# A change to a kernel

A Trainium2 kernel in Tile for eight cores. Each change is traced through the code before it is run; then its result is given, and at the end why.

## The inputs

From the reference program:

~~~python
D_MODEL = 2048
BATCH = 1
SEQ = 256
DEPTH = 2
HEAD_DIM = 64
N_Q_HEADS = 16
N_KV_HEADS = 4
GQA_GROUP = N_Q_HEADS // N_KV_HEADS
ATTN_WIDTH = N_Q_HEADS * HEAD_DIM
KV_WIDTH = N_KV_HEADS * HEAD_DIM
WINDOW = 128
BLOCK = 128
SSM_WIDTH = D_MODEL // 2
SSM_GROUP_CH = 16
SSM_GROUPS = SSM_WIDTH // SSM_GROUP_CH
SSM_STATE = 64
DT_MIN = 1e-3
DT_MAX = 1e-1
D_FF = -(-8 * D_MODEL // (3 * 256)) * 256
OFF_Q = 0
OFF_K = OFF_Q + ATTN_WIDTH
OFF_V = OFF_K + KV_WIDTH
OFF_U = OFF_V + KV_WIDTH
OFF_G = OFF_U + SSM_WIDTH
IN_WIDTH = OFF_G + 2 * D_MODEL
RMS_EPS = 1e-6
kernel_name = "hybrid_swa_sink_s5_gated_block"
~~~

The reference program's inputs, by name, type and shape, before any split over the cores:

~~~text
x: bfloat16 [1, 256, 2048]
norm_mix_g: bfloat16 [2, 2048]
w_in: bfloat16 [2, 2048, 6656]
gate_bias: bfloat16 [2, 4096]
q_norm_g: bfloat16 [2, 64]
k_norm_g: bfloat16 [2, 64]
attn_sinks: bfloat16 [2, 16]
ssm_lambda_re: bfloat16 [2, 64, 64]
ssm_lambda_im: bfloat16 [2, 64, 64]
ssm_log_dt: bfloat16 [2, 64]
ssm_b_re: bfloat16 [2, 64, 64, 16]
ssm_b_im: bfloat16 [2, 64, 64, 16]
ssm_c_re: bfloat16 [2, 64, 16, 64]
ssm_c_im: bfloat16 [2, 64, 16, 64]
ssm_d: bfloat16 [2, 1024]
ssm_glu_w: bfloat16 [2, 1024, 1024]
ssm_glu_b: bfloat16 [2, 1024]
w_attn_branch: bfloat16 [2, 1024, 2048]
w_ssm_branch: bfloat16 [2, 1024, 2048]
w_out: bfloat16 [2, 2048, 2048]
norm_ffn_g: bfloat16 [2, 2048]
w_ffn_in: bfloat16 [2, 2048, 11264]
w_ffn_out: bfloat16 [2, 5632, 2048]
~~~

## The kernel

This version passes the check below. Parts that the changes do not touch are left out, as marked.

~~~python
import contextlib
import math
import numpy as np
import ml_dtypes
import concourse.bass as bass
from concourse import mybir
F32 = mybir.dt.float32
BF = mybir.dt.bfloat16
HF = mybir.dt.float16
I32 = mybir.dt.int32
ALU = mybir.AluOpType
AF = mybir.ActivationFunctionType
AX = mybir.AxisListType
ALL8 = ("core_a", "core_b", "hbm")
GROUPS = [list(range(8))]
EPS = 1e-6
# ... lines 17 to 44 left out
def _consts():
    p = np.arange(128)
    t = np.arange(256)
    tv = np.broadcast_to(np.arange(128, dtype=np.float32), (128, 128))
    tm = np.broadcast_to((np.arange(128) > 0).astype(np.float32), (128, 128))
    rowmask = (p[:, None] // 32 == np.arange(4)[None]).astype(np.float32)
    parity = ((p[:, None] // 16) % 2 == np.arange(2)[None]).astype(np.float32)
    half = (p[:, None] // 64 == np.arange(2)[None]).astype(np.float32)
    dist = (p[:, None] - (t[None] - 128)).astype(np.float32)
# ... lines 54 to 62 left out
def kernel(tc, ins, outs):
    nc = tc.nc
    V, S, G, PE, SY = nc.vector, nc.scalar, nc.gpsimd, nc.tensor, nc.sync
    out = outs[0]
    cf, cb, csl = _consts()
    d_f = nc.inline_tensor(cf, name="c_f32")
    d_b = nc.inline_tensor(cb, name="c_bf16")
    d_sl = nc.inline_tensor(csl, name="c_slopes")
    NF = cf.shape[1]
    es = contextlib.ExitStack()
    with es:
        cpool = es.enter_context(tc.tile_pool(name="const", bufs=1))
        wpool = es.enter_context(tc.tile_pool(name="wts", bufs=1))
        apool = es.enter_context(tc.tile_pool(name="acts", bufs=1))
        ps_mm = es.enter_context(tc.psum_pool(name="psmm", bufs=5))
        ps_sm = es.enter_context(tc.psum_pool(name="pssm", bufs=3))
        pid = SY.partition_id()
        pid_g = G.partition_id()
        def ct(shape, dt, name):
            return cpool.tile(shape, dt, name=name)
        def at(shape, dt, tag, bufs):
            return apool.tile(shape, dt, name=tag, tag=tag, bufs=bufs)
        def mmps():
            return ps_mm.tile([128, 512], F32, name="mm", tag="mm")
        def smps(shape, dt):
# ... lines 88 to 93 stand in the diff
        cbt = ct([128, 640], BF, "cbt")
        SY.dma_start(out=cbt[:], in_=d_b[:, :])
        ident = cbt[:, 0:128]
        ident16 = ct([128, 128], HF, "ident16")
        V.tensor_copy(ident16[:], ident)
        ident32 = ct([128, 128], F32, "ident32")
        V.tensor_copy(ident32[:], ident)
        cmask = cbt[:, 128:640].rearrange("p (j c) -> p j c", j=4)
        W = [dict(), dict()]
        wq = []
        DEPTH_Q = 3
        def wdma(dst, src):
            i = SY.dma_start(out=dst, in_=src)
            if len(wq) >= DEPTH_Q:
                tc.add_manual_dep(i.ins, wq[-DEPTH_Q].ins.name,
                                  mybir.DependencyInfo(mybir.DependencyClass.Sync, mybir.DependencyReason.DATA),
                                  reason="weight queue depth")
            wq.append(i)
        def load_uv(l):
            wi = ins["w_in"][l].rearrange("(k p) c -> p k c", p=128)
            wA = W[l]["A"] = wpool.tile([128, 16, 192], BF, name="wA")
            for ks in (slice(0, 8), slice(8, 16)):
                wdma(wA[:, ks, 0:128], wi[:, ks, bass.ds(pid * 128 + 1536, 128)])
                wdma(wA[:, ks, 128:192], wi[:, ks, bass.ds((pid // 2) * 64 + 1280, 64)])
        def load_qk(l):
            wi = ins["w_in"][l].rearrange("(k p) c -> p k c", p=128)
            wQ = W[l]["Q"] = wpool.tile([128, 16, 192], BF, name="wQ")
            for ks in (slice(0, 8), slice(8, 16)):
                wdma(wQ[:, ks, 0:128], wi[:, ks, bass.ds(pid * 128, 128)])
                wdma(wQ[:, ks, 128:192], wi[:, ks, bass.ds((pid // 2) * 64 + 1024, 64)])
        def load_glu(l):
            gl = W[l]["glu"] = wpool.tile([128, 8, 128], BF, name="wglu")
            wdma(gl[:], ins["ssm_glu_w"][l].rearrange("(k p) c -> p k c", p=128))
        def load_gates(l):
            wi = ins["w_in"][l].rearrange("(k p) c -> p k c", p=128)
            wG = W[l]["G"] = wpool.tile([128, 16, 512], BF, name="wG")
            for ks in (slice(0, 8), slice(8, 16)):
                for a in range(2):
                    wdma(wG[:, ks, a * 256:a * 256 + 256], wi[:, ks, bass.ds(pid * 256 + 2560 + 2048 * a, 256)])
        def load_branch(l):
            for nm, src in (("ab", "w_attn_branch"), ("sb", "w_ssm_branch")):
                t = W[l][nm] = wpool.tile([128, 8, 256], BF, name="w" + nm)
                wdma(t[:], ins[src][l].rearrange("(k p) c -> p k c", p=128))
            t = W[l]["out"] = wpool.tile([128, 16, 256], BF, name="wout")
            for ks in (slice(0, 8), slice(8, 16)):
                wdma(t[:, ks], ins["w_out"][l].rearrange("(k p) c -> p k c", p=128)[:, ks])
        def load_ffn(l):
            wf = ins["w_ffn_in"][l].rearrange("(k p) c -> p k c", p=128)
            ch = W[l]["f"] = []
            for ci, (c0, cw) in enumerate(((0, 256), (256, 256), (512, 192))):
                halves = []
                for q in range(2):
                    t = wpool.tile([128, 8, 2, cw], BF, name=f"wf{ci}{q}")
                    for a in range(2):
                        wdma(t[:, :, a, :], wf[:, 8 * q:8 * q + 8, bass.ds(pid * FF + DFF * a + c0, cw)])
                    halves.append(t)
                ch.append(halves)
            wo = ins["w_ffn_out"][l]
            fo = W[l]["fo"] = []
            for k0, kn in ((0, 2), (2, 2), (4, 1)):
                t = wpool.tile([128, kn, 2048], BF, name=f"wfo{k0}")
                wdma(t[:], wo[128 * k0:128 * (k0 + kn)].rearrange("(k p) c -> p k c", p=128))
                fo += [t[:, i] for i in range(kn)]
# ... lines 157 to 163 stand in the diff
        gnf = ct([128, 2, 2, 2], F32, "gnf")
        V.tensor_copy(gnf[:], gn[:])
        xres = [ct([128, 256], F32, f"xres{h}") for h in range(2)]
        for h in range(2):
            V.tensor_copy(xres[h][:], xb_in[:, h])
        def bcast(stream, dst, src, **kw):
            with tc.collective(replica_groups=GROUPS, shared_outs=[dst], sems=1, stream=stream) as cc:
                inc = cc.remote_dma_broadcast_einops(dst, src, remote_sem=cc.sems[0], **kw)
                cc.wait_inc(cc.sems[0], inc if isinstance(inc, int) else 16, acquire=[dst])
        XG = {}
        XL = {}
        def send_x(h, which, l):
            pay = at([128, 258], HF, f"pay{h}", 1)
            junk = at([128, 256], HF, "junk", 1)
            sp = at([128, 1], F32, "sp", 2)
            S.activation(junk[:], xres[h][:], AF.Square, accum_out=sp[:])
            V.tensor_scalar(sp[:], sp[:], 1.0 / 2048.0, EPS / 8.0, ALU.mult, ALU.add)
            pb = pay[:, 256:258].bitcast(BF)
            V.tensor_copy(pb[:, 0:1], sp[:])
            V.tensor_tensor(pb[:, 1:2], sp[:], pb[:, 0:1], ALU.subtract)
            tp = smps([128, 2, 128], F32)
            for f in range(2):
                PE.transpose(tp[:, f], xres[h][:, 128 * f:128 * f + 128], ident32[:])
# ... lines 187 to 202 stand in the diff
            xm = at([128, n], F32, tag + "_x", 2)
            yi = y[:].bitcast(I32)
            V.tensor_scalar(yi, x[:].bitcast(I32), 1, None, ALU.logical_shift_right)
            V.tensor_scalar(xm[:], x[:], -0.5, None, ALU.mult)
            V.tensor_scalar(yi, yi, -1.0, 1597463007.0, ALU.mult, ALU.add)
            for _ in range(3):
                if n == 1:
                    V.scalar_tensor_tensor(t[:], y[:], xm[:], y[:], ALU.mult, ALU.mult)
                else:
                    V.tensor_tensor(t[:], y[:], y[:], ALU.mult)
                    V.tensor_tensor(t[:], t[:], xm[:], ALU.mult)
                V.scalar_tensor_tensor(y[:], t[:], 1.5, y[:], ALU.add, ALU.mult)
            return y
        def rstd_of(h, tag):
            xg = XG[h]
            ss = at([128, 1], F32, f"ss{h}", 2)
            V.tensor_reduce(ss[:], xg[:, :, 256:258].bitcast(BF), AX.XY, ALU.add)
# ... lines 220 to 251 stand in the diff
        pv = ct([128, 4, 2], BF, "pv")
        G.dma_start(out=pv[:, 0], in_=ins["ssm_d"][:, :].rearrange("l c -> c l"))
        G.dma_start(out=pv[:, 1], in_=ins["ssm_glu_b"][:, :].rearrange("l c -> c l"))
        for g in range(2):
            G.dma_start(out=pv[64 * g:64 * g + 64, 2], in_=ins["q_norm_g"][:, :].rearrange("l d -> d l"))
            G.dma_start(out=pv[64 * g:64 * g + 64, 3], in_=ins["k_norm_g"][:, :].rearrange("l d -> d l"))
        sk = ct([128, 2, 2], BF, "sk")
        G.dma_start(out=sk[:], in_=ins["attn_sinks"][:, :].unsqueeze(0).to_broadcast([128, 2, 2]))
        gbias = ct([128, 2, 2, 256], BF, "gbias")
        for a in range(2):
            G.dma_start(out=gbias[:, :, a, :],
# ... lines 263 to 268 stand in the diff
        lr = lamf[:, 0].rearrange("p l j -> p (l j)")
        li = lamf[:, 1].rearrange("p l j -> p (l j)")
        ld = lamf[:, 2].rearrange("p l j -> p (l j)")
        def pt(name):
            return ct([128, 8], F32, name)
        dtt, mag, f0, sn, sh = pt("dtt"), pt("mag"), pt("f0"), pt("sn"), pt("sh")
        t0, t1, t2, t3, fr, fi = pt("t0"), pt("t1"), pt("t2"), pt("t3"), pt("fr"), pt("fi")
        S.activation(dtt[:], ld, AF.Exp)
        V.tensor_tensor(t0[:], lr, dtt[:], ALU.mult)
        S.activation(mag[:], t0[:], AF.Exp)
        V.tensor_tensor(t1[:], li, dtt[:], ALU.mult)
        V.tensor_scalar(t1[:], t1[:], INV2PI, None, ALU.mult)
        V.tensor_scalar(t2[:], t1[:], MAGIC, MAGIC, ALU.add, ALU.subtract)
        V.tensor_tensor(f0[:], t1[:], t2[:], ALU.subtract)
        S.activation(sn[:], f0[:], AF.Sin, scale=TWO_PI)
        S.activation(sh[:], f0[:], AF.Sin, scale=PI_)
        mc, ms_ = pt("mc"), pt("ms128")
        def frac(dst, tmp, src):
            V.tensor_scalar(tmp, src, MAGIC, MAGIC, ALU.add, ALU.subtract)
            V.tensor_tensor(dst, src, tmp, ALU.subtract)
        def rot128():
            V.tensor_scalar(t1[:], f0[:], 128.0, None, ALU.mult)
            frac(t1[:], t2[:], t1[:])
            S.activation(ms_[:], t1[:], AF.Sin, scale=TWO_PI)
            S.activation(mc[:], t1[:], AF.Sin, scale=PI_)
            V.tensor_tensor(mc[:], mc[:], mc[:], ALU.mult)
            V.tensor_scalar(mc[:], mc[:], -2.0, 1.0, ALU.mult, ALU.add)
            V.tensor_tensor(mc[:], mc[:], mag[:], ALU.mult)
            V.tensor_tensor(ms_[:], ms_[:], mag[:], ALU.mult)
        def tables(l):
            F = at([128, 4, 128], F32, "m1", 1)
            N = at([128, 4, 128], F32, "m2", 1)
            for j in range(4):
                V.tensor_scalar(F[:, j], tv, f0[:, 4 * l + j:4 * l + j + 1], None, ALU.mult)
            frac(F[:], N[:], F[:])
            sinT = ct([128, 4, 128], BF, f"sinT{l}")
            cosT = ct([128, 4, 128], BF, f"cosT{l}")
            S.activation(N[:], F[:], AF.Sin, scale=PI_)
            S.activation(sinT[:], F[:], AF.Sin, scale=TWO_PI)
            S.activation(N[:], N[:], AF.Square)
            V.tensor_scalar(cosT[:], N[:], -2.0, 1.0, ALU.mult, ALU.add)
            P[l]["sin"], P[l]["cos"] = sinT, cosT
        def coeffs():
# ... lines 312 to 328 left out
        pvf = ct([128, 4, 2], F32, "pvf")
        kg8 = ct([128, 2], F32, "kg8")
        nsk = ct([128, 2, 2], F32, "nsk")
        bias = ct([128, 2, 256], F32, "bias")
        hgb = ct([128, 2], F32, "hgb")
        def misc_prep():
            V.tensor_copy(pvf[:], pv[:])
            V.tensor_scalar(kg8[:], pvf[:, 3], 8.0, None, ALU.mult)
            V.tensor_scalar(nsk[:], sk[:], -1.0, None, ALU.mult)
            for h in range(2):
                V.scalar_tensor_tensor(bias[:, h], dist, slope[:, h:h + 1], maskb, ALU.mult, ALU.add)
            V.tensor_scalar(hgb[:], pvf[:, 1], 0.5, None, ALU.mult)
        def layer_prep(l):
# ... lines 342 to 366 left out
            for ri in range(2):
                tp = smps([128, 128], BF)
                PE.transpose(tp[:], bbp[:, ri].rearrange("p j h -> p (j h)"), ident)
                bt = at([128, 4, 128], BF, f"BT{ri}", 1)
                V.tensor_tensor(bt[:], tp[:].unsqueeze(1).to_broadcast([128, 4, 128]),
                                rowmask.unsqueeze(2).to_broadcast([128, 4, 128]), ALU.mult)
                p["BT"].append(bt)
            cts = []
            for ri in range(2):
                cp = at([128, 2, 64], BF, "cp", 2)
                for g in range(2):
                    V.tensor_scalar(cp[:, g], cc_in[:, ri, l], parity[:, g:g + 1], None, ALU.mult)
                tp = smps([128, 128], BF)
                PE.transpose(tp[:], cp[:].rearrange("p g q -> p (g q)"), ident)
                for sgn in ((1.0, -1.0) if ri == 0 else (-1.0,)):
                    c = at([128, 4, 128], BF, f"CT{ri}{int(sgn > 0)}", 1)
                    V.scalar_tensor_tensor(c[:], tp[:].unsqueeze(1).to_broadcast([128, 4, 128]), sgn, cmask,
                                           ALU.mult, ALU.mult)
                    cts.append(c)
            p["Cr"], p["nCr"], p["nCi"] = cts
            dd = at([128, 128], BF, "dd", 1)
            V.tensor_scalar(dd[:], ident, pvf[:, 0, l:l + 1], None, ALU.mult)
            p["D"] = dd
        vpad = [[ct([128, 192], HF, f"vpad{b}_{q}") for b in range(2)] for q in range(2)]
# ... lines 391 to 502 stand in the diff
                for j in range(4):
                    PE.matmul(bp[:, j], p["BT"][ri][:, j], uT[:], start=True, stop=True)
                S.activation(bu[:, ri], bp[:], AF.Copy)
            m1 = at([128, 2, 4, 128], BF, "m1", 1)
            m2 = at([128, 2, 4, 128], BF, "m2", 1)
            for ri in range(2):
                V.tensor_tensor(m1[:, ri], bu[:, ri], p["cos"][:], ALU.mult)
                V.tensor_tensor(m2[:, ri], bu[:, ri], p["sin"][:], ALU.mult)
            bp_ = at([128, 2, 4, 128], BF, "bprime", 1)
            V.tensor_tensor(bp_[:, 0], m1[:, 0], m2[:, 1], ALU.add)
            V.tensor_tensor(bp_[:, 1], m1[:, 1], m2[:, 0], ALU.subtract)
            if h == 1:
                c2 = CARRY[l]
                V.tensor_tensor(bp_[:, :, :, 0], bp_[:, :, :, 0], c2[:], ALU.add)
            w = at([128, 2, 4, 128], BF, "wscan", 1)
# ... lines 518 to 523 stand in the diff
                sl = slice(4 * l, 4 * l + 4)
                V.tensor_tensor(c2[:], w[:, :, :, 127], mc[:, sl].unsqueeze(1).to_broadcast([128, 2, 4]), ALU.mult)
# ... lines 526 to 536 stand in the diff
                for j in range(4):
                    PE.matmul(y[:], cm[:, j], src[:, j], start=False, stop=(cm is p["nCr"] and j == 3))
            q = at([128, 128], F32, "gq", 1)
            S.activation(q[:], y[:], AF.Square)
            V.tensor_scalar(q[:], q[:], 0.044715, 1.0, ALU.mult, ALU.add)
            V.tensor_tensor(q[:], q[:], y[:], ALU.mult)
# ... lines 543 to 648 stand in the diff
                        lhs, rhs = actT5[h][:, n // 2], w5[:, 512 * (n % 2):512 * (n % 2) + 512]
                    PE.matmul(ps[:], lhs, rhs, start=(k == 0), stop=(k == 5))
                dst = src[:, 2 * n:2 * n + 2].rearrange("p s c -> p (s c)")
                if n % 2 == 0:
# ... lines 653 to 696 stand in the diff
~~~

## The check

Each version is built for the chip and then run in the instruction-level simulator with its race detector on. The run must end, and the outputs must be finite and agree with the reference within bounds. A version can fail by a data race, a semaphore race, a deadlock, NaN or inf, wrong values, a read of memory that it has not written, or a refusal by the build. The simulator fills memory that was never written with NaN and refuses most reads of bytes that still belong to an earlier tile. Tile gives a tile its slot at its first write; tiles of one tag take their slots in the order in which the code first writes them, while other ready work may be reordered; a deadlock over slots is found when the kernel is built.

## Change 1, to the kernel above

~~~diff
--- before.py
+++ after.py
@@ -88,6 +88,8 @@
             return ps_sm.tile(shape, dt, name="sm", tag="sm")
         xb_in = at([128, 2, 256], BF, "tg0", 1)
         SY.dma_start(out=xb_in[:], in_=ins["x"][0].rearrange("(h p) c -> p h c", p=128))
+        warm = ct([128, 1], F32, "warm")
+        V.memset(warm[:], 0.0)
         gn = ct([128, 2, 2, 2], BF, "gn")
         SY.dma_start(out=gn[:, 0], in_=ins["norm_mix_g"][:, :].rearrange("l (f p) -> p l f", p=128))
         SY.dma_start(out=gn[:, 1], in_=ins["norm_ffn_g"][:, :].rearrange("l (f p) -> p l f", p=128))
@@ -157,7 +159,24 @@
             fo5 = W[l]["fo5"] = wpool.tile([128, 1024], BF, name="wfo5")
             for a in range(2):
                 wdma(fo5[64 * a:64 * a + 64, :], wo[640:704, 1024 * a:1024 * a + 1024])
+        S.activation(warm[:], warm[:], AF.Square)
         load_uv(0)
+        cfa = at([128, 640], F32, "fsrc", 1)
+        SY.dma_start(out=cfa[:], in_=d_f[:, 0:640])
+        tv, dist, maskb = cfa[:, 0:128], cfa[:, 128:384], cfa[:, 384:640]
+        cft = ct([128, NF - 640], F32, "cft")
+        SY.dma_start(out=cft[:], in_=d_f[:, 640:NF])
+        o = 0
+        tm = cft[:, o:o + 128]; o += 128
+        rowmask = cft[:, o:o + 4]; o += 4
+        parity = cft[:, o:o + 2]; o += 2
+        halfm = cft[:, o:o + 2]; o += 2
+        lam = ct([128, 3, 2, 4], BF, "lam")
+        S.dma_start(out=lam[:, 0], in_=ins["ssm_lambda_re"][:, :, :].rearrange("l (j g) p -> (g p) l j", g=2))
+        S.dma_start(out=lam[:, 1], in_=ins["ssm_lambda_im"][:, :, :].rearrange("l (j g) p -> (g p) l j", g=2))
+        ldt = ins["ssm_log_dt"][:, :].rearrange("l (j g) -> g l j", g=2)
+        for g in range(2):
+            S.dma_start(out=lam[64 * g:64 * g + 64, 2], in_=ldt[g].unsqueeze(0).to_broadcast([64, 2, 4]))
         actT5 = [ct([128, 2, 128], HF, f"actT5_{h}") for h in range(2)]
         for h in range(2):
             G.memset(actT5[h][:], 0.0)
@@ -187,16 +206,20 @@
             V.tensor_scalar(pay[:, 0:128], tp[:, 0], gnf[:, which, l, 0:1], None, ALU.mult)
             S.activation(pay[:, 128:256], tp[:, 1], AF.Copy, scale=gnf[:, which, l, 1:2])
             xg = at([128, 8, 258], HF, f"xg{h}", 1)
-            bcast(f"s{h}", xg[:], pay[:], repeat="R p c -> S p R c")
-            XG[h] = xg
-            if which == 0:
-                lo = at([128, 256], HF, "lo", 1)
+            if which == 1:
+                bcast(f"x{h}", xg[:], pay[:], repeat="R p c -> S p R c")
+            else:
+                lo = at([128, 256], HF, f"lo{h}", 1)
                 for f in range(2):
                     V.scalar_tensor_tensor(lo[:, 128 * f:128 * f + 128], tp[:, f], gnf[:, which, l, f:f + 1],
                                            pay[:, 128 * f:128 * f + 128], ALU.mult, ALU.subtract)
                 xl = at([128, 8, 256], HF, f"big{h}", 1)
-                bcast(f"s{h}", xl[:], lo[:], repeat="R p c -> S p R c")
+                with tc.collective(replica_groups=GROUPS, shared_outs=[xg[:], xl[:]], sems=2, stream=f"x{h}") as cc:
+                    for sem, dst, src in ((cc.sems[0], xg, pay), (cc.sems[1], xl, lo)):
+                        cc.remote_dma_broadcast_einops(dst[:], src[:], remote_sem=sem, repeat="R p c -> S p R c")
+                        cc.wait_inc(sem, 16, acquire=[dst[:]])
                 XL[h] = xl
+            XG[h] = xg
         def rsqrt(x, n, tag):
             y = at([128, n], F32, tag, 2)
             t = at([128, n], F32, tag + "_t", 2)
@@ -220,32 +243,14 @@
             return rsqrt(ss, 1, f"{tag}{h}")
         def xstat(h, k):
             return XG[h][:, k // 2, (k % 2) * 128:(k % 2) * 128 + 128]
+        es.enter_context(tc.manual_schedule(engines={mybir.EngineType.PE}))
         for h in range(2):
             send_x(h, 0, 0)
         load_qk(0)
         load_glu(0)
-        load_gates(0)
-        load_branch(0)
-        load_ffn(0)
-        cfa = at([128, 640], F32, "fsrc", 1)
-        G.dma_start(out=cfa[:], in_=d_f[:, 0:640])
-        tv, dist, maskb = cfa[:, 0:128], cfa[:, 128:384], cfa[:, 384:640]
-        cft = ct([128, NF - 640], F32, "cft")
-        G.dma_start(out=cft[:], in_=d_f[:, 640:NF])
-        o = 0
-        tm = cft[:, o:o + 128]; o += 128
-        rowmask = cft[:, o:o + 4]; o += 4
-        parity = cft[:, o:o + 2]; o += 2
-        halfm = cft[:, o:o + 2]; o += 2
-        lam = ct([128, 3, 2, 4], BF, "lam")
-        G.dma_start(out=lam[:, 0], in_=ins["ssm_lambda_re"][:, :, :].rearrange("l (j g) p -> (g p) l j", g=2))
-        G.dma_start(out=lam[:, 1], in_=ins["ssm_lambda_im"][:, :, :].rearrange("l (j g) p -> (g p) l j", g=2))
-        ldt = ins["ssm_log_dt"][:, :].rearrange("l (j g) -> g l j", g=2)
-        for g in range(2):
-            G.dma_start(out=lam[64 * g:64 * g + 64, 2], in_=ldt[g].unsqueeze(0).to_broadcast([64, 2, 4]))
         bb_in = ct([128, 2, 2, 4, 16], BF, "bb_in")
-        G.dma_start(out=bb_in[:, 0], in_=ins["ssm_b_re"][:, :, :, :].rearrange("l (j g) p h -> (g p) l j h", g=2))
-        G.dma_start(out=bb_in[:, 1], in_=ins["ssm_b_im"][:, :, :, :].rearrange("l (j g) p h -> (g p) l j h", g=2))
+        S.dma_start(out=bb_in[:, 0], in_=ins["ssm_b_re"][:, :, :, :].rearrange("l (j g) p h -> (g p) l j h", g=2))
+        S.dma_start(out=bb_in[:, 1], in_=ins["ssm_b_im"][:, :, :, :].rearrange("l (j g) p h -> (g p) l j h", g=2))
         cc_in = ct([128, 2, 2, 64], BF, "cc_in")
         G.dma_start(out=cc_in[:, 0], in_=ins["ssm_c_re"][:, :, :, :].rearrange("l g h p -> (g h) l p"))
         G.dma_start(out=cc_in[:, 1], in_=ins["ssm_c_im"][:, :, :, :].rearrange("l g h p -> (g h) l p"))
@@ -263,6 +268,9 @@
                         in_=ins["gate_bias"][:, bass.ds(pid_g * 256 + 2048 * a, 256)].unsqueeze(0).to_broadcast([128, 2, 256]))
         slope = ct([128, 2], F32, "slope")
         G.dma_start(out=slope[:], in_=d_sl[bass.ds(pid_g, 1), :].to_broadcast([128, 2]))
+        load_gates(0)
+        load_branch(0)
+        load_ffn(0)
         P = [dict(), dict()]
         lamf = ct([128, 3, 2, 4], F32, "lamf")
         V.tensor_copy(lamf[:], lam[:])
@@ -391,112 +399,79 @@
         for q in range(2):
             for b in range(2):
                 G.memset(vpad[q][b][:, 64:128], 0.0)
-        tables(0)
-        coeffs()
-        rot128()
-        misc_prep()
-        layer_prep(0)
-        tables(1)
         ST = {}
-        def s1(l, h):
+        EV = {}
+        LOCK = set()
+        def drive(tasks):
+            t = 0.0
+            dve = 0.0
+            live = []
+            for prio, g in tasks:
+                live.append(dict(g=g, prio=prio, ready=0.0, y=next(g)))
+            while live:
+                best = None
+                for a in live:
+                    y = a["y"]
+                    if any(e not in EV for e in y.get("need", ())):
+                        continue
+                    if y.get("lock") in LOCK:
+                        continue
+                    r = max([a["ready"]] + [EV[e] for e in y.get("need", ())])
+                    if y.get("now"):
+                        key = (-1, 0, a["prio"])
+                    elif r <= t:
+                        key = (0, 0, a["prio"])
+                    else:
+                        key = (1, r, a["prio"])
+                    if best is None or key < best[0]:
+                        best = (key, a, r)
+                assert best is not None, [a["y"] for a in live]
+                _, a, r = best
+                lk = a["y"].get("lock")
+                if lk:
+                    LOCK.add(lk)
+                now = a["y"].get("now")
+                try:
+                    y = next(a["g"])
+                except StopIteration:
+                    live.remove(a)
+                    continue
+                if not now:
+                    t = max(t, r) + y.get("c", 0.0)
+                if y.get("dve"):
+                    dve = max(dve, t + y.get("pre", 0.0)) + y["dve"]
+                    a["ready"] = dve + y.get("lat", 0.0)
+                else:
+                    a["ready"] = t + y.get("lat", 0.0)
+                for e, lat in y.get("set", {}).items():
+                    EV[e] = (a["ready"] if y.get("dve") else t) + lat
+                for u in y.get("unlock", ()):
+                    LOCK.discard(u)
+                a["y"] = y
+        def xk(x, k):
+            return x[:, k // 2, (k % 2) * 128:(k % 2) * 128 + 128]
+        def t_ssm(l, h):
+            yield dict(need=[("X", l, h)])
             st = ST[l, h] = {}
-            r = st["r"] = rstd_of(h, "rm")
+            p = P[l]
+            xg = st["xg"] = XG[h]
+            st["xl"] = XL[h]
             w = W[l]["A"]
             ps = mmps()
             for k in range(16):
-                PE.matmul(ps[:, 0:192], xstat(h, k), w[:, k, 0:192], start=(k == 0), stop=(k == 15))
+                PE.matmul(ps[:, 0:192], xk(xg, k), w[:, k], start=(k == 0), stop=(k == 15))
+            r = st["r"] = rstd_of(h, "rm")
             u = at([128, 128], HF, f"u{h}", 1)
             V.tensor_scalar(u[:], ps[:, 0:128], r[:], None, ALU.mult)
             vp = vpad[l][h]
             S.activation(vp[:].rearrange("p (a d) -> p a d", d=64)[:, 0::2, :],
                          ps[:, 128:192].unsqueeze(1).to_broadcast([128, 2, 64]), AF.Copy, scale=r[:])
-            st["xg"] = XG[h]
-            st["u"] = u
-        def s1q(l, h):
-            st = ST[l, h]
-            w = W[l]["Q"]
-            ps = mmps()
-            for k in range(16):
-                PE.matmul(ps[:, 0:192], xstat(h, k), w[:, k], start=(k == 0), stop=False)
-            xl = XL[h]
-            for k in range(16):
-                PE.matmul(ps[:, 0:192], xl[:, k // 2, (k % 2) * 128:(k % 2) * 128 + 128], w[:, k],
-                          start=False, stop=(k == 15))
-            qk = at([128, 3, 64], F32, f"qk{h}", 1)
-            S.activation(qk[:].rearrange("p a d -> p (a d)"), ps[:, 0:192], AF.Copy, scale=st["r"][:])
-            st["qk"] = qk
-        KP = {}
-        def attn(l, h):
-            st = ST[l, h]
-            qk = st["qk"]
-            nb = h + 1
-            sq = at([128, 3, 64], F32, "sq", 1)
-            V.tensor_tensor(sq[:], qk[:], qk[:], ALU.mult)
-            ss = at([128, 3], F32, "ssq", 2)
-            V.tensor_reduce(ss[:], sq[:], AX.X, ALU.add)
-            V.tensor_scalar(ss[:], ss[:], 64.0 * EPS, None, ALU.add)
-            ss = rsqrt(ss, 3, "rq")
-            qn = at([128, 3, 2, 64], F32, "qn", 1)
-            for i in range(3):
-                V.tensor_scalar(qn[:, i], qk[:, i].unsqueeze(1).to_broadcast([128, 2, 64]), ss[:, i:i + 1], None, ALU.mult)
-            tp = smps([128, 3, 128], F32)
-            for i in range(3):
-                PE.transpose(tp[:, i], qn[:, i].rearrange("p a d -> p (a d)"), ident32[:])
-            qT = at([128, 2, 128], HF, "qT", 1)
-            S.activation(qT[:], tp[:, 0:2], AF.Copy, scale=pvf[:, 2, l:l + 1])
-            V.scalar_tensor_tensor(qT[64:128], tp[64:128, 0:2], pvf[64:128, 2, l:l + 1], qT[64:128], ALU.mult, ALU.subtract)
-            if h == 0:
-                KP[l] = at([128, 2, 256], HF, "kpad", 1)
-            kp = KP[l]
-            bl = slice(128 * h, 128 * h + 128)
-            S.activation(kp[:, 0, bl], tp[:, 2], AF.Copy, scale=kg8[:, l:l + 1])
-            V.scalar_tensor_tensor(kp[:, 1, bl], tp[:, 2], kg8[:, l:l + 1], kp[:, 0, bl], ALU.mult, ALU.subtract)
-            nk = 128 * nb
-            sc = smps([128, 2, nk], F32)
-            for hd in range(2):
-                for i in range(2):
-                    PE.matmul(sc[:, hd], qT[:, hd], kp[:, i, 0:nk], start=(i == 0), stop=(i == 1))
-            s = at([128, 2, nk], F32, "s", 1)
-            V.tensor_tensor(s[:], sc[:], bias[:, :, 256 - nk:256], ALU.add)
-            nm = at([128, 2], F32, "nm", 2)
-            V.tensor_reduce(nm[:], s[:], AX.X, ALU.max, negate=True)
-            V.tensor_tensor(nm[:], nm[:], nsk[:, l], ALU.min)
-            p = at([128, 2, nk], HF, "p", 1)
-            sm = at([128, 2], F32, "sm_", 2)
-            e = at([128, 2], F32, "es", 2)
-            V.tensor_tensor(e[:], nm[:], nsk[:, l], ALU.subtract)
-            S.activation(e[:], e[:], AF.Exp)
-            for hd in range(2):
-                S.activation(p[:, hd], s[:, hd], AF.Exp, bias=nm[:, hd:hd + 1], accum_out=sm[:, hd:hd + 1])
-            V.tensor_tensor(sm[:], sm[:], e[:], ALU.add)
-            V.reciprocal(sm[:], sm[:])
-            for hd in range(2):
-                V.tensor_scalar(p[:, hd], p[:, hd], sm[:, hd:hd + 1], None, ALU.mult)
-            pp = smps([128, 2 * nb, 128], HF)
-            for hd in range(2):
-                for b in range(nb):
-                    PE.transpose(pp[:, hd * nb + b], p[:, hd, 128 * b:128 * b + 128], ident16[:])
-            pT = at([128, 2 * nb, 128], HF, "pT", 1)
-            V.tensor_copy(pT[:], pp[:])
-            yps = smps([128, 128], F32)
-            n = 0
-            for hd in range(2):
-                for b in range(nb):
-                    PE.matmul(yps[:], vpad[l][b][:, 64 * hd:64 * hd + 128], pT[:, hd * nb + b],
-                              start=(n == 0), stop=(n == 2 * nb - 1))
-                    n += 1
-            ya = at([128, 128], HF, f"ya{h}", 1)
-            S.activation(ya[:], yps[:], AF.Copy)
-            yg = at([128, 8, 128], HF, f"yag{h}", 1)
-            bcast(f"a{h}", yg[:], ya[:], repeat="R p c -> S p R c")
-            st["yag"] = yg
-        CARRY = {}
-        def ssm(l, h):
-            st, p = ST[l, h], P[l]
+            yield dict(c=1.6, lat=0.7, set={("S1", l, h): 0.0})
             tp = smps([128, 128], HF)
-            PE.transpose(tp[:], st["u"][:], ident16[:])
+            PE.transpose(tp[:], u[:], ident16[:])
             uT = at([128, 128], HF, f"uT{h}", 1)
             V.tensor_copy(uT[:], tp[:])
+            yield dict(c=0.1, lat=0.4, need=[("PREP", l)] + ([("C2", l)] if h else []), lock="ssm")
             bu = at([128, 2, 4, 128], BF, "bu", 1)
             for ri in range(2):
                 bp = smps([128, 4, 128], F32)
@@ -518,6 +493,12 @@
             for ri in range(2):
                 V.tensor_tensor_scan(w[:, ri].rearrange("p j t -> p (j t)"), p["d0"][:].rearrange("p j t -> p (j t)"),
                                      bp_[:, ri].rearrange("p j t -> p (j t)"), 0.0, ALU.mult, ALU.add)
+            pc = at([128, 2, 4, 128], BF, "m1", 1)
+            pz = at([128, 2, 4, 128], BF, "m2", 1)
+            for ri in range(2):
+                V.tensor_tensor(pc[:, ri], w[:, ri], p["cos"][:], ALU.mult)
+                V.tensor_tensor(pz[:, ri], w[:, ri], p["sin"][:], ALU.mult)
+            sets = {}
             if h == 0:
                 c2 = CARRY[l] = at([128, 2, 4], F32, "c2", 1)
                 ca = at([128, 2, 4], F32, "ca", 1)
@@ -526,11 +507,8 @@
                 V.tensor_tensor(ca[:], w[:, :, :, 127], ms_[:, sl].unsqueeze(1).to_broadcast([128, 2, 4]), ALU.mult)
                 V.tensor_tensor(c2[:, 0], c2[:, 0], ca[:, 1], ALU.subtract)
                 V.tensor_tensor(c2[:, 1], c2[:, 1], ca[:, 0], ALU.add)
-            pc = at([128, 2, 4, 128], BF, "m1", 1)
-            pz = at([128, 2, 4, 128], BF, "m2", 1)
-            for ri in range(2):
-                V.tensor_tensor(pc[:, ri], w[:, ri], p["cos"][:], ALU.mult)
-                V.tensor_tensor(pz[:, ri], w[:, ri], p["sin"][:], ALU.mult)
+                sets = {("C2", l): 0.0}
+            yield dict(c=0.85, pre=0.5, dve=6.5, lat=0.1, set=sets)
             y = smps([128, 128], F32)
             PE.matmul(y[:], p["D"][:], uT[:], start=True, stop=False)
             for src, cm in ((pc[:, 0], p["Cr"]), (pz[:, 0], p["nCi"]), (pc[:, 1], p["nCi"]), (pz[:, 1], p["nCr"])):
@@ -543,106 +521,210 @@
             S.activation(q[:], q[:], AF.Tanh, scale=math.sqrt(2.0 / math.pi))
             g2 = at([128, 128], HF, f"g2{h}", 1)
             V.scalar_tensor_tensor(g2[:], q[:], 1.0, y[:], ALU.add, ALU.mult)
-            gg = at([128, 8, 128], HF, f"big{h}", 1)
-            bcast(f"s{h}", gg[:], g2[:], repeat="R p c -> S p R c")
+            gg = at([128, 8, 128], HF, f"gg{h}", 1)
+            bcast(f"g{h}", gg[:], g2[:], repeat="R p c -> S p R c")
+            yield dict(c=1.3, lat=4.5, unlock=["ssm"])
             z = smps([128, 128], F32)
             for k in range(8):
                 PE.matmul(z[:], W[l]["glu"][:, k], gg[:, k], start=(k == 0), stop=(k == 7))
-            th = at([128, 128], F32, "gth", 1)
+            th = at([128, 128], F32, "gq", 1)
             S.activation(th[:], z[:], AF.Tanh, bias=hgb[:, l:l + 1], scale=0.25)
             y2 = at([128, 128], HF, f"y2{h}", 1)
             V.scalar_tensor_tensor(y2[:], th[:], 1.0, g2[:], ALU.add, ALU.mult)
             yg = at([128, 8, 128], HF, f"ysg{h}", 1)
-            bcast(f"s{h}", yg[:], y2[:], repeat="R p c -> S p R c")
+            bcast(f"y{h}", yg[:], y2[:], repeat="R p c -> S p R c")
             st["ysg"] = yg
-        def s2(l, h):
+            yield dict(c=0.55, set={("Y", l, h): 3.8, ("GLU", l, h): 0.0})
+        KP = {}
+        CARRY = {}
+        def t_attn(l, h):
+            yield dict(need=[("S1", l, h)])
+            st = ST[l, h]
+            w = W[l]["Q"]
+            ps = mmps()
+            for k in range(16):
+                PE.matmul(ps[:, 0:192], xk(st["xg"], k), w[:, k], start=(k == 0), stop=False)
+            yield dict(c=1.6, need=[("XL", l, h)])
+            for k in range(16):
+                PE.matmul(ps[:, 0:192], xk(st["xl"], k), w[:, k], start=False, stop=(k == 15))
+            qk = at([128, 3, 64], F32, f"qk{h}", 1)
+            S.activation(qk[:].rearrange("p a d -> p (a d)"), ps[:, 0:192], AF.Copy, scale=st["r"][:])
+            yield dict(c=1.6, need=["MISC"] + ([("AT", l, 0)] if h else []), lock="attn", set={("QK", l, h): 0.0}, lat=0.4)
+            nb = h + 1
+            sq = at([128, 3, 64], F32, "qn", 1)
+            V.tensor_tensor(sq[:], qk[:], qk[:], ALU.mult)
+            ss = at([128, 3], F32, "ssq", 2)
+            V.tensor_reduce(ss[:], sq[:], AX.X, ALU.add)
+            V.tensor_scalar(ss[:], ss[:], 64.0 * EPS, None, ALU.add)
+            ss = rsqrt(ss, 3, "rq")
+            qn = at([128, 3, 2, 64], F32, "qn", 1)
+            for i in range(3):
+                V.tensor_scalar(qn[:, i], qk[:, i].unsqueeze(1).to_broadcast([128, 2, 64]), ss[:, i:i + 1], None, ALU.mult)
+            yield dict(dve=2.4, lat=0.1)
+            tp = smps([128, 3, 128], F32)
+            for i in range(3):
+                PE.transpose(tp[:, i], qn[:, i].rearrange("p a d -> p (a d)"), ident32[:])
+            qT = at([128, 2, 128], HF, "qT", 1)
+            S.activation(qT[:], tp[:, 0:2], AF.Copy, scale=pvf[:, 2, l:l + 1])
+            V.scalar_tensor_tensor(qT[64:128], tp[64:128, 0:2], pvf[64:128, 2, l:l + 1], qT[64:128], ALU.mult, ALU.subtract)
+            if h == 0:
+                KP[l] = at([128, 2, 256], HF, "kpad", 1)
+            kp = KP[l]
+            bl = slice(128 * h, 128 * h + 128)
+            S.activation(kp[:, 0, bl], tp[:, 2], AF.Copy, scale=kg8[:, l:l + 1])
+            V.scalar_tensor_tensor(kp[:, 1, bl], tp[:, 2], kg8[:, l:l + 1], kp[:, 0, bl], ALU.mult, ALU.subtract)
+            yield dict(c=0.4, dve=0.8, pre=0.3, lat=0.3)
+            nk = 128 * nb
+            sc = smps([128, 2, nk], F32)
+            for hd in range(2):
+                for i in range(2):
+                    PE.matmul(sc[:, hd], qT[:, hd], kp[:, i, 0:nk], start=(i == 0), stop=(i == 1))
+            sx = at([128, 2, nk], F32, "s", 1)
+            V.tensor_tensor(sx[:], sc[:], bias[:, :, 256 - nk:256], ALU.add)
+            nm = at([128, 2], F32, "nm", 2)
+            V.tensor_reduce(nm[:], sx[:], AX.X, ALU.max, negate=True)
+            V.tensor_tensor(nm[:], nm[:], nsk[:, l], ALU.min)
+            p = at([128, 2, nk], HF, "p", 1)
+            sm = at([128, 2], F32, "sm_", 2)
+            e = at([128, 2], F32, "es", 2)
+            V.tensor_tensor(e[:], nm[:], nsk[:, l], ALU.subtract)
+            for hd in range(2):
+                S.activation(p[:, hd], sx[:, hd], AF.Exp, bias=nm[:, hd:hd + 1], accum_out=sm[:, hd:hd + 1])
+            S.activation(e[:], e[:], AF.Exp)
+            V.tensor_tensor(sm[:], sm[:], e[:], ALU.add)
+            V.reciprocal(sm[:], sm[:])
+            for hd in range(2):
+                V.tensor_scalar(p[:, hd], p[:, hd], sm[:, hd:hd + 1], None, ALU.mult)
+            yield dict(c=0.3 * nb, dve=1.2, lat=2.0)
+            pp = smps([128, 2 * nb, 128], HF)
+            for hd in range(2):
+                for b in range(nb):
+                    PE.transpose(pp[:, hd * nb + b], p[:, hd, 128 * b:128 * b + 128], ident16[:])
+            pT = at([128, 2 * nb, 128], HF, "pT", 1)
+            V.tensor_copy(pT[:], pp[:])
+            yield dict(c=0.15 * nb, lat=0.4)
+            yps = smps([128, 128], F32)
+            n = 0
+            for hd in range(2):
+                for b in range(nb):
+                    PE.matmul(yps[:], vpad[l][b][:, 64 * hd:64 * hd + 128], pT[:, hd * nb + b],
+                              start=(n == 0), stop=(n == 2 * nb - 1))
+                    n += 1
+            ya = at([128, 128], HF, f"ya{h}", 1)
+            S.activation(ya[:], yps[:], AF.Copy)
+            yg = at([128, 8, 128], HF, f"yag{h}", 1)
+            bcast(f"a{h}", yg[:], ya[:], repeat="R p c -> S p R c")
+            st["yag"] = yg
+            yield dict(c=0.2, set={("YA", l, h): 3.6, ("AT", l, h): 0.0}, unlock=["attn"])
+        def t_gate(l, h):
+            yield dict(need=[("S1", l, h)])
             st = ST[l, h]
             ps = mmps()
             w = W[l]["G"]
-            xg = st["xg"]
             for k in range(16):
-                PE.matmul(ps[:], xg[:, k // 2, (k % 2) * 128:(k % 2) * 128 + 128], w[:, k], start=(k == 0), stop=(k == 15))
-            gz = at([128, 512], F32, "gz", 1)
-            V.scalar_tensor_tensor(gz[:], ps[:], st["r"][:], gbias[:, l].rearrange("p a c -> p (a c)"), ALU.mult, ALU.add)
+                PE.matmul(ps[:], xk(st["xg"], k), w[:, k], start=(k == 0), stop=(k == 15))
+                if k % 4 == 3 and k < 15:
+                    yield dict(c=1.05)
+            V.scalar_tensor_tensor(ps[:], ps[:], st["r"][:], gbias[:, l].rearrange("p a c -> p (a c)"), ALU.mult, ALU.add)
             tg = at([128, 512], HF, f"tg{h}", 1)
-            S.activation(tg[:], gz[:], AF.Tanh, scale=0.5)
+            S.activation(tg[:], ps[:], AF.Tanh, scale=0.5)
             st["tg"] = tg
-        def s4(l, h):
+            yield dict(c=1.05, set={("TG", l, h): 0.0})
+        def t_merge(l, h):
+            yield dict(need=[("YA", l, h), ("TG", l, h)])
             st = ST[l, h]
             ps = mmps()
-            for i, (nm, g) in enumerate((("ab", "yag"), ("sb", "ysg"))):
-                for k in range(8):
-                    PE.matmul(ps[:, 256 * i:256 * i + 256], st[g][:, k], W[l][nm][:, k], start=(k == 0), stop=(k == 7))
+            for k in range(8):
+                PE.matmul(ps[:, 0:256], st["yag"][:, k], W[l]["ab"][:, k], start=(k == 0), stop=(k == 7))
             tg = st["tg"]
-            ma = at([128, 256], F32, "ma", 1)
+            ma = at([128, 256], HF, f"ma{h}", 1)
             V.scalar_tensor_tensor(ma[:], tg[:, 0:256], 1.0, ps[:, 0:256], ALU.add, ALU.mult)
+            yield dict(c=1.05, need=[("Y", l, h)])
+            ps = mmps()
+            for k in range(8):
+                PE.matmul(ps[:, 0:256], st["ysg"][:, k], W[l]["sb"][:, k], start=(k == 0), stop=(k == 7))
             ms = at([128, 256], F32, "ms", 1)
-            V.scalar_tensor_tensor(ms[:], tg[:, 256:512], 1.0, ps[:, 256:512], ALU.add, ALU.mult)
-            mg = at([128, 256], HF, "mg", 1)
+            V.scalar_tensor_tensor(ms[:], tg[:, 256:512], 1.0, ps[:, 0:256], ALU.add, ALU.mult)
+            mg = at([128, 256], HF, f"mg{h}", 1)
             V.scalar_tensor_tensor(mg[:], ms[:], 0.25, ma[:], ALU.mult, ALU.add)
+            yield dict(c=1.05, lat=1.1)
             tp = smps([128, 2, 128], HF)
             for f in range(2):
                 PE.transpose(tp[:, f], mg[:, 128 * f:128 * f + 128], ident16[:])
             mT = at([128, 2, 128], HF, f"mT{h}", 1)
             S.activation(mT[:], tp[:], AF.Copy, scale=0.5)
             mgg = at([128, 8, 256], HF, f"big{h}", 1)
-            bcast(f"s{h}", mgg[:], mT[:].rearrange("p f t -> p (f t)"), repeat="R p c -> S p R c")
-            st["mgg"] = mgg
-        def s5(l, h):
-            st = ST[l, h]
+            bcast(f"m{h}", mgg[:], mT[:].rearrange("p f t -> p (f t)"), repeat="R p c -> S p R c")
+            yield dict(c=0.15, lat=4.5, set={("S4", l, h): 0.0})
             ps = mmps()
             for k in range(16):
-                PE.matmul(ps[:, 0:256], st["mgg"][:, k // 2, (k % 2) * 128:(k % 2) * 128 + 128], W[l]["out"][:, k],
-                          start=(k == 0), stop=(k == 15))
+                PE.matmul(ps[:, 0:256], xk(mgg, k), W[l]["out"][:, k], start=(k == 0), stop=(k == 15))
+                if k == 7:
+                    yield dict(c=1.05)
             V.tensor_tensor(xres[h][:], xres[h][:], ps[:, 0:256], ALU.add)
+            yield dict(c=1.05, lat=0.7, set={("S5", l, h): 0.0})
             send_x(h, 1, l)
+            yield dict(c=0.45, set={("X2", l, h): 5.0})
         CH = (256, 256, 192)
-        def s6(l, h):
-            st = ST[l, h]
+        def t_ffn(l, h):
+            yield dict(need=[("X2", l, h)])
+            xg = XG[h]
             r = rstd_of(h, "rf")
             hr = at([128, 1], F32, "hr", 2)
             V.tensor_scalar(hr[:], r[:], 0.5, None, ALU.mult)
             r2 = at([128, 1], F32, "r2", 2)
             V.tensor_tensor(r2[:], r[:], hr[:], ALU.mult)
-            xg = XG[h]
             actT = []
+            def turn(ci, ac):
+                tp = smps([128, 2, 128], HF)
+                PE.transpose(tp[:, 0], ac[:, 0:128], ident16[:])
+                PE.transpose(tp[:, 1], ac[:, 128:256], ident16[:])
+                if ci < 2:
+                    a = at([128, 2, 128], HF, f"aT{h}", 2)
+                    S.activation(a[:], tp[:], AF.Copy)
+                    actT.extend([a[:, 0], a[:, 1]])
+                else:
+                    a = at([128, 128], HF, f"aT4{h}", 1)
+                    S.activation(a[:], tp[:, 0], AF.Copy)
+                    for q in range(2):
+                        V.tensor_copy(actT5[h][64 * q:64 * q + 64, q], tp[64 * q:64 * q + 64, 1])
+                    actT.append(a[:])
+            prev = None
             for ci, cw in enumerate(CH):
                 ps = mmps()
                 pv_ = ps[:].rearrange("p (a c) -> p a c", a=2)
                 w = W[l]["f"][ci]
                 for k in range(16):
-                    PE.matmul(pv_[:, :, 0:cw], xg[:, k // 2, (k % 2) * 128:(k % 2) * 128 + 128], w[k // 8][:, k % 8],
-                              start=(k == 0), stop=(k == 15))
-                th = at([128, 256], HF, "fth", 2)
+                    PE.matmul(pv_[:, :, 0:cw], xk(xg, k), w[k // 8][:, k % 8], start=(k == 0), stop=(k == 15))
+                    if k % 4 == 3:
+                        if prev is not None and k == 11:
+                            turn(*prev)
+                            prev = None
+                        if k < 15:
+                            yield dict(c=2 * cw * 4 / 1950.0)
+                th = at([128, 256], HF, f"fth{h}", 1)
                 S.activation(th[:, 0:cw], pv_[:, 0, 0:cw], AF.Tanh, scale=hr[:])
-                tt = at([128, 256], HF, "ftt", 2)
+                tt = at([128, 256], HF, f"ftt{h}", 1)
                 V.scalar_tensor_tensor(tt[:, 0:cw], th[:, 0:cw], 1.0, pv_[:, 0, 0:cw], ALU.add, ALU.mult)
-                ac = at([128, 256], HF, "fac", 2)
+                ac = at([128, 256], HF, f"fac{h}", 1)
                 V.scalar_tensor_tensor(ac[:, 0:cw], pv_[:, 1, 0:cw], r2[:], tt[:, 0:cw], ALU.mult, ALU.mult)
-                tp = smps([128, 2, 128], HF)
-                PE.transpose(tp[:, 0], ac[:, 0:128], ident16[:])
-                if ci < 2:
-                    PE.transpose(tp[:, 1], ac[:, 128:256], ident16[:])
-                    a = at([128, 2, 128], HF, f"aT{h}", 2)
-                    S.activation(a[:], tp[:], AF.Copy)
-                    actT += [a[:, 0], a[:, 1]]
-                else:
+                if ci == 2:
                     V.tensor_copy(ac[:, 192:256], ac[:, 128:192])
-                    PE.transpose(tp[:, 1], ac[:, 128:256], ident16[:])
-                    a = at([128, 128], HF, f"aT4{h}", 1)
-                    S.activation(a[:], tp[:, 0], AF.Copy)
-                    for q in range(2):
-                        S.activation(actT5[h][64 * q:64 * q + 64, q], tp[64 * q:64 * q + 64, 1], AF.Copy)
-                    actT += [a[:]]
-            st["actT"] = actT
-        def s7(l, h):
-            st = ST[l, h]
-            actT = st["actT"]
+                prev = (ci, ac)
+                yield dict(c=2 * cw * 4 / 1950.0, lock="s7" if ci == 2 else None,
+                           set={("S6", l, h): 0.0} if ci == 2 else {})
             w, w5 = W[l]["fo"], W[l]["fo5"]
             src = at([128, 8, 256], HF, "fsrc", 1)
+            pss = [mmps(), mmps()]
+            for n in range(2):
+                for k in range(4):
+                    PE.matmul(pss[n][:], actT[k], w[k][:, 512 * n:512 * n + 512], start=(k == 0), stop=False)
+            yield dict(c=2.1)
+            turn(*prev)
+            yield dict(c=0.1, lat=0.7)
             for n in range(4):
-                ps = mmps()
-                for k in range(6):
+                ps = pss[n] if n < 2 else mmps()
+                for k in range(4 if n < 2 else 0, 6):
                     if k < 5:
                         lhs, rhs = actT[k], w[k][:, 512 * n:512 * n + 512]
                     else:
@@ -653,44 +735,50 @@
                     S.activation(dst, ps[:], AF.Copy)
                 else:
                     V.tensor_copy(dst, ps[:])
+                if n < 3:
+                    yield dict(c=0.52 if n < 2 else 1.57)
             rc = at([128, 8, 256], HF, f"big{h}", 1)
-            bcast(f"s{h}", rc[:], src[:], rearrange="R p S c -> S p R c")
+            bcast(f"f{h}", rc[:], src[:], rearrange="R p S c -> S p R c")
             V.tensor_tensor(rc[:, 0:4], rc[:, 0:4], rc[:, 4:8], ALU.add)
             V.tensor_tensor(rc[:, 0:2], rc[:, 0:2], rc[:, 2:4], ALU.add)
-            a3 = at([128, 256], F32, "fs3", 1)
+            a3 = at([128, 256], F32, "ms", 1)
             V.tensor_tensor(a3[:], rc[:, 0], rc[:, 1], ALU.add)
             if l == 0:
                 V.tensor_tensor(xres[h][:], xres[h][:], a3[:], ALU.add)
+                yield dict(c=1.57, lat=6.5, unlock=["s7"], set={("S7", l, h): 0.0})
                 send_x(h, 0, 1)
+                yield dict(c=0.45, set={("X", 1, h): 4.5, ("XL", 1, h): 6.0})
             else:
-                xo = at([128, 256], BF, f"xo{h}", 1)
+                xo = at([128, 256], BF, f"lo{h}", 1)
                 V.tensor_tensor(xo[:], xres[h][:], a3[:], ALU.add)
                 xf = at([128, 8, 256], BF, f"big{h}", 1)
-                bcast(f"s{h}", xf[:], xo[:], repeat="R p c -> S p R c")
+                bcast(f"o{h}", xf[:], xo[:], repeat="R p c -> S p R c")
                 SY.dma_start(out=out[0, 128 * h:128 * h + 128, :], in_=xf[:].rearrange("p r c -> p (r c)"))
-        def mix(l, h):
-            s1(l, h)
-            s1q(l, h)
-            ssm(l, h)
-            attn(l, h)
-            s2(l, h)
-            s4(l, h)
-            s5(l, h)
-        def ffn(l, h):
-            s6(l, h)
-            s7(l, h)
-        mix(0, 0)
-        mix(0, 1)
-        layer_prep(1)
-        load_uv(1)
-        load_qk(1)
-        load_glu(1)
-        load_gates(1)
-        load_branch(1)
-        ffn(0, 0)
-        mix(1, 0)
-        ffn(0, 1)
-        load_ffn(1)
-        mix(1, 1)
-        ffn(1, 0)
-        ffn(1, 1)
+                yield dict(c=1.57, unlock=["s7"])
+        def t_load():
+            for need, f in ((("S1", 0, 1), load_uv), (("QK", 0, 1), load_qk), (("GLU", 0, 1), load_glu),
+                            (("TG", 0, 1), load_gates), (("S5", 0, 1), load_branch), (("S7", 0, 1), load_ffn)):
+                yield dict(need=[need], now=True)
+                f(1)
+        def t_prep():
+            yield dict(now=True)
+            tables(0)
+            coeffs()
+            yield dict(lat=14.0)
+            layer_prep(0)
+            yield dict(c=0.4, lat=0.0, set={("PREP", 0): 3.0})
+            rot128()
+            misc_prep()
+            yield dict(set={"MISC": 3.0}, need=[("GLU", 0, 0)])
+            tables(1)
+            yield dict(need=[("GLU", 0, 1), ("S4", 0, 0)], lat=3.0)
+            layer_prep(1)
+            yield dict(c=0.4, set={("PREP", 1): 3.0})
+        EV.update({("X", 0, 0): 10.0, ("X", 0, 1): 12.0, ("XL", 0, 0): 15.0, ("XL", 0, 1): 17.0})
+        tasks = [(0, t_load()), (5, t_prep())]
+        for l in range(2):
+            for h in range(2):
+                b = 100 * l + 10 * h
+                tasks += [(b + 1, t_ssm(l, h)), (b + 2, t_attn(l, h)), (b + 0, t_merge(l, h)),
+                          (b + 300, t_gate(l, h)), (b + 120, t_ffn(l, h))]
+        drive(tasks)
~~~

### Trace

1. Hunks in order.
- `warm`: a new [128,1] F32 constant tile, memset, then Square in place.
- Constants: `cfa` (tag `fsrc`) and `cft` move to the SY queue; `lam` and `bb_in` to the ACT queue.
- `send_x`: `lo` becomes `lo{h}`; xg and xl share one collective with `sems=2` on stream `x{h}`.
- `manual_schedule` on PE only; gates, branch and ffn loads move later.
- `mix`/`ffn` calls become generators run by `drive`, with EV times and locks `ssm`, `attn`, `s7`.
- Tags: `gg{h}` new; `sq`→`qn`, `gth`→`gq`, `fs3`→`ms`, `xo`→`lo{h}`, `fth/ftt/fac` and `ma/mg` per h; `gz` goes, so the gate sum lands in its PSUM bank.
- FFN: transposes deferred through `turn`; two `pss` banks begun with k 0..3.

2. Moved reads. `tv`, `rowmask`, `lam` are written by DMAs coded before `tables(0)`. `warm` is memset before its activation. `CARRY`, `KP`, `EV`, `CH` are bound before `drive(tasks)` resumes any body that reads them. `bb_in` on ACT is a plain BF-to-BF copy; HWDGE in the Trainium skill forbids cast and accumulate, and this is neither.

3. Driver, first trips. `t_prep` and `t_load` carry `now`, but `t_load` lacks S1(0,1). `tables(0)`, `coeffs()` run at t=0, ready 14. ssm00 at 10 → 11.6, sets S1(0,0). attn00 first half → 13.2. ssm00 transpose → 13.3. ssm01 → 14.9, sets S1(0,1), and `load_uv(1)` follows at once: both readers of the layer-0 `wA` are already coded. `layer_prep(0)` → 15.3, PREP=18.3. attn00 second half → 16.9.

4. Question: PREP is set before `rot128()` is coded, and ssm00 reads `mc` and `ms_`. Could ssm00 get there first? At 16.9 `t_prep` is ready at priority 5, while ssm00 must wait until 18.3. So `rot128()` and `misc_prep()` are coded at 16.9, ahead of `V.tensor_tensor(c2[:], w[:, :, :, 127], mc[:, sl]...`. MISC becomes 19.9.

5. Middle trips. ssm01 transpose → 17.0, attn01 first half → 18.6, ssm00 scan segment → 19.45 with dve=26.45 and C2 at 26.55. attn01 second half → 21.05. attn00 takes lock `attn`. gate00 → 25.25, gate01 two parts → 27.35, ssm00 output → 28.65 and it unlocks `ssm`. ssm01 scan segment → 29.5, ready 36.6. gate01 finishes near 32.0. ssm00 glu at 33.15 → 33.7, setting GLU(0,0).

6. Suspicion: at 33.7 `tables(1)` becomes ready, while `pc` (tag `m1`) and `pz` (tag `m2`) of ssm01 still wait for the matmuls at 36.6. F and N of `tables(1)` take those one-slot tags. Is that a slot cycle? First writes go in code order: pc, then F. F's write must wait for the y matmuls to release pc. Those matmuls depend on pc, pz, `Cr` and earlier PE work, none of which reads F, N, `sinT1` or `cosT1`; layer-1 tables are read only after PREP(1). PE keeps code order, but `engines={mybir.EngineType.PE}` leaves Vector free to run other ready work past a blocked F. A release depends on all accessors, so late readers of pc count. No cycle on the printed lines, though this is the tightest spot.

7. `fsrc`: `tables(1)` reads `tv` in `cfa`. The next `fsrc` tile is `src` in ffn00, coded only after X2(0,0), far past 33.7. The order holds.

8. Layer-1 weights against their names. `W[1]["f"]` exists after S7(0,1); ffn10 (priority 220) needs X2(1,0). That chain from S1(1,0) holds about 35 of modelled latency. ffn01 (130) has about 18 of work, and only its 0.7 wait lets a lower one in. `W[1]["G"]` follows TG(0,1): gate01 at 310 has zero latency between parts, so gate10 at 400 cannot pass it, and GLU(0,1) precedes layer 1. `W[1]["ab"]` follows S5(0,1), at priority 10 against 100. No KeyError is visible.

9. One-slot tags. `p`, `s`, `pT`, `qn` stay inside one hold of lock `attn`; within that, `sq` dies at `tensor_reduce` before the new `qn` is written. `gq`: `q` and `th` each live and die inside one segment, so interleaving of h0 and h1 is harmless. `fac{h}`: chunk 0 is turned at k=11 of chunk 1, ahead of chunk 1's `ac`; chunk 1 at k=11 of chunk 2; chunk 2 after the pss start. So `actT` has four entries when `actT[k]`, k 0..3, is read, and five before k=4. `aT{h}` needs two slots and has two. `hr`/`r2` have two slots and at most two ffns overlap. `big{h}` runs xl, mgg, rc, xl, mgg, rc, xf; merge starts only with YA, after xl's readers.

10. `layer_prep(1)` rewrites `BT`, `CT`, `dd` after GLU(0,1), past their last layer-0 matmuls. Lines 342 to 366 are left out, so their other tags are not judged.

11. PSUM. `mm` has five slots. Lock `s7` keeps a second pss pair away, and n=2 opens after pss[1] is evacuated. `sm` tiles never cross a yield. Each split accumulation has its own bank with `start=(k == 0)`, and `first_mm` clears only its own bank, as the Trainium skill's PSUM page states. The interrupted `pss` groups resume with start False at k=4 in their own bank.

12. Gate in place: `V.scalar_tensor_tensor(ps[:], ps[:], st["r"][:], gbias...` has one PSUM tensor input, an F32 output, and SBUF `gbias`. The Trainium skill allows one PSUM tensor input and 4-byte writes. The following ACT read of the same bank is a tracked dependency. `ma` in fp16 rounds ahead of an already fp16 `mg`, so error grows little.

13. Space: `gg` +4096, `lo` +512, `mg` +512; `sq` −768, `gz` −2048, `gth` −512, `fs3` −1024, `xo` −1024. The net is about −256 bytes before the tiny `warm`. No pressure.

14. Collective. `cc.wait_inc(sem, 16, acquire=[dst[:]])` fixes 16, where the helper uses `inc if isinstance(inc, int) else 16`. Is an integer other than 16 returned? The printed lines do not say, and the Trainium skill does not say. Each destination has its own semaphore, so the two broadcasts cannot fill each other's count. Every core runs the same order: first send, first wait, second send, so no cross-core cycle appears. This stays open, as does mixing one and two semaphores on stream `x{h}`.

15. Weighing. No certain fault emerges. The riskiest new access is F of `tables(1)` taking `m1` while `pc` awaits PE; step 6 finds no cycle there. The residual risks are a slot deadlock there, then the fixed 16. The forecast is that the version passes.

Verdict before the run: it passes the check (chance of passing: 68 in 100).

### Result

The version read memory that it had not written, or went out of bounds.

~~~text
concourse.bass_interp.WorkerFailure: Worker process crashed during simulation: 1 (exit code 1), 2 (exit code 1), 4 (exit code 1), 5 (exit code 1), 7 (exit code 1), 8 (exit code 1)
Worker 1 raised RuntimeError: Attempt to read data for sbuf tensor pvf_291 (id: 69) accessed memory that's uninitialized
(The other workers' errors are in this exception's `raised`, and on stderr.)
~~~

## Why change 1 failed

Another version passed the same check. Against the failing version:

~~~diff
--- before.py
+++ after.py
@@ -765,11 +765,10 @@
             tables(0)
             coeffs()
             yield dict(lat=14.0)
+            misc_prep()
             layer_prep(0)
-            yield dict(c=0.4, lat=0.0, set={("PREP", 0): 3.0})
             rot128()
-            misc_prep()
-            yield dict(set={"MISC": 3.0}, need=[("GLU", 0, 0)])
+            yield dict(c=0.4, lat=0.0, set={("PREP", 0): 3.0, "MISC": 3.0}, need=[("GLU", 0, 0)])
             tables(1)
             yield dict(need=[("GLU", 0, 1), ("S4", 0, 0)], lat=3.0)
             layer_prep(1)
~~~

The rule is the check's, confirmed by the message: most reads of a tile are refused until that tile's bytes have been written. `pvf` is created by `pvf = ct([128, 4, 2], F32, "pvf")`, and in the printed lines only `V.tensor_copy(pvf[:], pv[:])` inside `misc_prep()` writes it. `layer_prep(l)` reads it in `V.tensor_scalar(dd[:], ident, pvf[:, 0, l:l + 1], None, ALU.mult)`.

The passing kernel called `misc_prep()` and then `layer_prep(0)`. In `t_prep`, `layer_prep(0)` is called first and `misc_prep()` only after a further yield. By the trace's driver times that is 15.3 against 16.9, but the times do not matter, because one generator fixes the order. When the `dd` read is coded no write of `pvf` exists, so it can depend on none; the later copy must follow it. The read therefore meets unwritten bytes on every schedule. The message names the tensor, not the instruction, so `dd` is the likely reader; lines 342 to 366 are left out and may hold an earlier one.

Hunk 1 cures this by putting `misc_prep()` before `layer_prep(0)`. By the code a chip would be harmed too (not run): `dd` becomes `p["D"]`, so layer 0's `PE.matmul(y[:], p["D"][:], uT[:]...` would use a diagonal scaled by whatever SBUF held.

The trace in hindsight. Step 2 is true as far as it goes but left the gap. Under "Moved reads" it checked `tv`, `rowmask`, `lam`, `warm`, `CARRY`, `KP`, `EV` and `CH`, but not `pvf`, whose writer had moved behind a reader. Step 4 then had the exact order in hand, `layer_prep(0)` at 15.3 and `misc_prep()` at 16.9, and asked only about `mc`, `ms_` and MISC. It never asked whether `misc_prep()` also serves a reader that does not wait for MISC. The `dd` line, printed in the kernel before the change, shows a reader under PREP; the removed lines, with `misc_prep()` directly above `layer_prep(0)`, show the order that was lost. Step 10 set `layer_prep`'s inputs aside and looked only at its outputs.

Step 14 is also wrong in part. "first send, first wait, second send" treats `cc.wait_inc` as a wait on the engine; by default it only declares a count, which later accesses of the `acquire` buffer await. Its open count closes: eight senders add 2 each, giving 16. The passing version keeps those lines. Step 15 is false where it says that no certain fault emerges: the read of `pvf` fails on every schedule, and neither of the two risks it names is what the message reports.

To carry over. When a change reorders setup calls, list every tile that each moved helper writes and find each reader inside the helpers that now run before it, not only the consumers of the event that the helper announces.
